# A change to a kernel

A Trainium2 kernel in raw Bass. Each change is traced through the code before it is run; then its result is given, and at the end why.

## The inputs

From the reference program:

~~~python
D_MODEL = 1024
BATCH = 1
SEQ = 256
DEPTH = 2
D_FF = 2816
EPS = 1e-6
NSA_HEADS = 8
NSA_KV_GROUPS = 2
HEAD_DIM = 64
NSA_WIDTH = NSA_HEADS * HEAD_DIM
KV_WIDTH = NSA_KV_GROUPS * HEAD_DIM
CMP_BLOCK = 32
CMP_STRIDE = 16
CMP_HIDDEN = 128
SLC_BLOCK = 64
RATIO = SLC_BLOCK // CMP_STRIDE
SLC_TOP_N = 16
WINDOW = 512
Q_BLOCK = 128
FORCE_BONUS = 1e4
CONV_WIDTH = 512
CONV_K = 3
IN_SIZES = (NSA_WIDTH, 3 * NSA_HEADS, KV_WIDTH, KV_WIDTH, KV_WIDTH, KV_WIDTH,
            KV_WIDTH, KV_WIDTH, CONV_WIDTH, CONV_WIDTH, CONV_WIDTH)
IN_COLS = sum(IN_SIZES)
IN_SPLITS = tuple(int(s) for s in np.cumsum(IN_SIZES)[:-1])
MIX_OUT = NSA_WIDTH + CONV_WIDTH
RWKV_HEAD = 64
RWKV_HEADS = D_MODEL // RWKV_HEAD
DECAY_LORA = 64
AAA_LORA = 64
GATE_LORA = 128
LNX_EPS = 64e-5
DEPTH_2 = 1
MEM_LEN = 256
SSD_HEADS = 16
SSD_HEAD_DIM = 64
SSD_INNER = SSD_HEADS * SSD_HEAD_DIM
SSD_GROUPS = 4
SSD_STATE = 128
SSD_CONV = 4
SSD_CHUNK = 128
ATT_HEADS = 16
ATT_HEAD_DIM = 64
KV_RANK = 256
def setup_inputs(seed=0):
    out = dict(first_inputs(seed))
    for name, value in second_inputs(seed + 1).items():
        if name != "x":
            out[name + "_2"] = value
    for name, value in third_inputs(seed + 2).items():
        if name != "x":
            out[name + "_3"] = value
    return out
def setup_inputs(seed=0):
    import zlib
    import numpy as np
    out = dict(_drawn_inputs(seed))
    spreads = {}
    factors = {'gla_b_gate_3': 3.42, 'gla_norm_3': 35.028, 'kv_norm_3': 23.006, 'swa_sinks_3': 64.0}
    for name, (base, spread) in spreads.items():
        noise = np.random.default_rng([zlib.crc32(name.encode()), seed]).standard_normal(out[name].shape)
        drawn = base * np.exp(spread * noise) if base else spread * noise
        out[name] = __import__('jax').numpy.asarray(drawn.astype(out[name].dtype))
    for name, factor in factors.items():
        out[name] = (out[name] * factor).astype(out[name].dtype)
    return out
~~~

## The kernel

This version passes the check below. Parts that the changes do not touch are left out, as marked.

~~~python
import itertools
from contextlib import ExitStack
import numpy as np
import concourse.bass as bass
from concourse import mybir
P = 128
D = 1024
FF = 2816
NF = FF // P
T1 = 256
T3 = 272
W3 = 320
# ... lines 13 to 33 left out
COLS, NCOL = table(
# ... lines 35 to 37 left out
    + [(f"ln{i}_{s}_2", 8) for i in range(1, 5) for s in "gb"]
# ... lines 39 to 97 left out
def bc(ap, *shape):
    full = list(ap.shape) + list(shape)
    for _ in shape:
# ... lines 101 to 113 left out
    def wait_ge(self, h, v):
        if self.top.get(id(h), 0) < v:
            self.top[id(h)] = v
            self.e.wait_ge(h, v)
# ... lines 118 to 136 left out
    def act(self, o, a, f, **kw):
        return self.e.activation(o, a, f, **kw)
    def mm(self, o, a, b, first=True, final=True, loose=False):
        return self.e.matmul(o, a, b, start=first, stop=final, skip_group_check=loose)
# ... lines 141 to 148 left out
class Weights:
    def __init__(self, K):
        self.K, self.units = K, []
# ... lines 152 to 154 left out
        self.hi_, _ = K.place("hi", NHI * UNIT, F32R)
# ... lines 156 to 158 left out
        self.his, self.before, self.last = [], [], {}
    def add(self, *aps, spare=None, at=()):
        first, at = len(self.units), list(at)
        for i, ap in enumerate(aps):
            w, key = first + i, self.nring % NHI
            if i in at:
                key = id(spare), at.index(i) % len(spare)
                self.his.append(spare[key[1]])
            else:
                self.his.append(self.hi_[:, key * UNIT:(key + 1) * UNIT])
                self.nring += 1
            self.before.append(self.last.get(key))
            self.last[key] = w
            self.units.append(ap)
# ... lines 173 to 184 left out
    def hi(self, act, upto):
        for w in range(self.at_act, min(upto, len(self.units))):
# ... lines 187 to 195 left out
        hi, lo = self.views(w)
        return e.tt(lo, self.raw[:, r:r + UNIT], hi.bitcast(F32), ALU.subtract)
    def lo(self, dve, upto):
        for w in range(self.at_dve, min(upto, len(self.units))):
            if w % 3 != 2:
                self.low(dve, w).then_inc(self.cvl, 1)
            self.at_dve = w + 1
    def lo_pool(self, pool, upto):
        for w in range(self.at_pool, min(upto, len(self.units))):
# ... lines 205 to 214 left out
class K:
    def __init__(self, nc, ctx, d, out):
# ... lines 217 to 220 left out
        self.W = Weights(self)
# ... lines 222 to 231 left out
        self.yT = p3(self.place("yT", 8 * T3)[0][:, :], 8)
# ... lines 233 to 237 left out
        self.small, _ = self.place("small", 464)
# ... lines 239 to 243 left out
    def hold(self, pe, bank, n):
        for _ in range(n):
# ... lines 246 to 261 left out
        def buf(n, *shape):
            v = self.A[:, pos[0]:pos[0] + n]
            pos[0] += n
            assert pos[0] <= self.NA, (pos[0], self.NA)
            if shape:
                names = "abcd"[:len(shape)]
                v = v.rearrange("p (%s) -> p %s" % (" ".join(names), " ".join(names)), **dict(zip(names, shape)))
            return v
# ... lines 270 to 280 left out
    def own(self, name, n):
        i, self.nown = self.nown, self.nown + 1
        if i == len(self.owns):
            self.owns.append(name)
# ... lines 285 to 300 left out
        self.K = K
# ... lines 302 to 305 left out
        K, W = self.K, self.K.W
# ... lines 307 to 323 left out
        K, late = self.K, self.asked
# ... lines 325 to 341 left out
        self.K, self.prev, self.ol = K, prev, K.sem("out")
    def pe(self, pe):
        pass
    def act(self, act):
        for k in range(8):
            self.prev.upd_act(act, k)
# ... lines 348 to 358 left out
    def __init__(self, K, T, mult, add, bank, sq=None):
        self.K, self.T, self.mult, self.add, self.bank = K, T, mult, add, bank
# ... lines 361 to 366 left out
        K, ps = self.K, self.K.ps[self.bank]
# ... lines 368 to 396 left out
        K = self.K
# ... lines 398 to 401 left out
class RmsExit:
    BANK = 6
    COPIED = (3, 5)
    def __init__(self, K, T, down, gain, j, half, over=None, sq=None):
        self.K, self.T, self.down, self.over = K, T, down, over
# ... lines 407 to 413 left out
        K, more = self.K, self.T == T3
        pe.wait_ge(*self.y(0))
        self.norm.sums(pe, [(0, self.pr(0)), (7, self.ysq(7))])
        K.hold(pe, 3, 6 if more else 4)
        self.norm.spread(pe)
        K.hold(pe, 3, 5)
    def act(self, act):
        K, T = self.K, self.T
        for n in range(8):
            act.wait_ge(*self.down.bank(n))
            act.act(self.sq[:, n, 0:T], self.down.ps(n)[:, 0:T], ACT.Square).then_inc(self.ysq.h, 1)
            if n in self.COPIED:
                act.act(K.yT[:, n, 0:T], self.down.ps(n)[:, 0:T], ACT.Copy).then_inc(self.ya.h, 1)
            if n in (1, 4):
                self.K.W.hi(act, self.down.upto(4 + n // 4))
    def added(self, dve, k, j):
        T = self.T
        return dve.tt(self.sq[:, k, 0:T], self.sq[:, k, 0:T], self.sq[:, j, 0:T], ALU.add)
    def dve(self, dve):
        K, T = self.K, self.T
        for n in range(8):
            if n == 6:
                dve.wait_ge(*self.ysq(6))
                dve.turn()
                self.added(dve, 0, 6).then_inc(self.pr.h, 1)
                self.norm.variance(dve, self.over)
            dve.wait_ge(*self.ysq(n))
            if n in (1, 3, 5):
                dve.mark(self.added(dve, n - 1, n))
            if n == 3:
                dve.turn()
# ... lines 445 to 455 stand in the diff
    def x(self, k):
        return self.xu(k)
    def upd_act(self, act, k):
        pass
    def upd_dve(self, dve, k):
        K, T = self.K, self.T
        dve.wait_ge(*self.norm.spr(0))
        if k in self.COPIED:
            dve.wait_ge(*self.ya(self.COPIED.index(k)))
        x, y = K.xT[:, k, 0:T], K.yT[:, k, 0:T]
        dve.mark(dve.stt(y, y, self.gain(k), self.norm.out, ALU.mult, ALU.mult))
        dve.turn()
        dve.tt(x, x, y, ALU.add).then_inc(self.xu.h, 1)
    def upd_pool(self, pool):
        pass
class LayerExit:
    def __init__(self, K, T, down, n, half):
        self.K, self.T, self.down, self.n = K, T, down, n
        self.f = 2.0 if half else 1.0
        self.norm = Norm(K, T, 1.0 / D, self.f * self.f * 1e-5, 6)
        self.y, self.mn, self.yc, self.ysq, self.pr = [
            K.sig(*a) for a in (("y", 8), ("mean", 1), ("yc", 8), ("ysq", 8), ("pair", 3))]
        self.yn, self.xa = K.sig("yn", 8), K.sig("xa", 8)
        self.mean = down.ps(2)
    def means(self, pe):
        K, T = self.K, self.T
        pe.wait_ge(*self.y(2))
        for k in range(8):
            pe.wait_ge(*self.y(k))
            t = pe.mm(self.mean[:, 0:T], K.ones, K.yT[:, k, 0:T], k == 0, k == 7)
# ... lines 486 to 489 left out
        K = self.K
# ... lines 491 to 498 left out
    def act(self, act):
        K, T = self.K, self.T
        K.W.hi(act, self.down.upto(5))
        for k in range(8):
            act.wait_ge(*self.yc(k))
            act.act(K.sq[:, k, 0:T], K.yT[:, k, 0:T], ACT.Square).then_inc(self.ysq.h, 1)
    def dve(self, dve):
        K, T = self.K, self.T
        for n in range(8):
            dve.wait_ge(*self.down.bank(n))
            dve.stt(K.yT[:, n, 0:T], K.xT[:, n, 0:T], ALPHA * self.f, self.down.ps(n)[:, 0:T],
                    ALU.mult, ALU.add).then_inc(self.y.h, 1)
            if n in (2, 4):
                K.W.lo(dve, self.down.upto(3 + n // 2))
        dve.wait_ge(*self.mn(0))
        dve.wait_ge(*self.y(7))
        for k in range(8):
            y = K.yT[:, k, 0:T]
# ... lines 517 to 522 left out
    def pool(self, pool):
        self.K.W.lo_pool(pool, self.down.upto(5))
# ... lines 525 to 527 left out
    def upd_act(self, act, k):
        K, T = self.K, self.T
        act.wait_ge(*self.yn(k))
        act.act(K.xT[:, k, 0:T], K.yT[:, k, 0:T], ACT.Identity,
                bias=K.col(f"ln{self.n}_b_2", k)).then_inc(self.xa.h, 1)
    def upd_dve(self, dve, k):
        K, T = self.K, self.T
        dve.wait_ge(*self.norm.spr(0))
        y = K.yT[:, k, 0:T]
# ... lines 537 to 540 left out
    def __init__(self, K, T, prev, gain, j, kept=True, led=False, bank=4):
        self.K, self.T, self.prev, self.led = K, T, prev, led
# ... lines 543 to 550 left out
        self.var, self.after = K.small[:, 0:3], 4e-6
    def act(self, act):
        K, T = self.K, self.T
        if self.start:
            act.wait_ge(*K.enter.gains())
            for k in range(8):
                self.high(act, k)
            K.W.hi(act, 4)
            K.enter.all(act)
            for k in range(8):
                self.square(act, k)
            return
        self.prev.upd_act(act, 0)
        for k in range(8):
            if k < 7:
                self.prev.upd_act(act, k + 1)
            self.high(act, k)
            self.square(act, k)
# ... lines 569 to 574 left out
        K, T = self.K, self.T
# ... lines 576 to 590 left out
        K, T = self.K, self.T
# ... lines 592 to 594 left out
        K, T = self.K, self.T
# ... lines 596 to 612 left out
class Again(Lazy):
    def __init__(self, K, T, lead, gain, j):
        self.K, self.T, self.prev, self.lead = K, T, lead, lead
# ... lines 616 to 619 left out
    def act(self, act):
        for k in range(8):
            act.wait_ge(*self.lead.done(max(k, 1)))
            self.high(act, k)
        self.lead.empty(act)
# ... lines 625 to 631 left out
    def root(self, pool):
        self.lead.turned(pool, self.rs)
# ... lines 634 to 636 left out
        self.K, self.T, self.prev = K, T, prev
        self.hh, self.hl = K.sig("hh", 8), K.sig("hl", 8)
    def act(self, act):
        K, T = self.K, self.T
        self.prev.upd_act(act, 0)
        for k in range(8):
            if k < 7:
                self.prev.upd_act(act, k + 1)
            act.wait_ge(*self.prev.x(k))
            act.act(K.X[T][0][:, k, 0:T], K.xT[:, k, 0:T], ACT.Copy).then_inc(self.hh.h, 1)
    def dve(self, dve):
        K, T = self.K, self.T
# ... lines 649 to 660 left out
    def __init__(self, K, T, prev, gain, j=0, parts=True):
        self.K, self.T, self.prev, self.parts = K, T, prev, parts
# ... lines 663 to 673 left out
    def act(self, act):
        K, T = self.K, self.T
        for k in range(8):
            self.prev.upd_act(act, k)
            act.wait_ge(*self.prev.x(k))
            act.act(K.sq[:, k, 0:T], K.xT[:, k, 0:T], ACT.Square).then_inc(self.sq.h, 1)
        for k in range(8 * self.parts):
            act.wait_ge(*self.wh(k))
            act.act(K.X[T][0][:, k, 0:T], K.sq[:, k, 0:T], ACT.Copy).then_inc(self.hh.h, 1)
    def dve(self, dve):
        K, T = self.K, self.T
# ... lines 685 to 700 left out
class Down:
    BANKS = (6, 7, 0, 1, 2, 3, 4, 5)
    def __init__(self, K, T, name, src, nk, ready, free=None, spare=()):
        self.K, self.T, self.src, self.nk, self.ready, self.free = K, T, src, nk, ready, free
        self.u = K.W.add(*[K.d[name][j] for j in range(nk)], spare=spare, at=range(nk - len(spare), nk))
        self.after = self.u + nk
# ... lines 707 to 709 left out
    def upto(self, n):
        return min(self.after + n, self.reach)
# ... lines 712 to 716 left out
        K, T, nk = self.K, self.T, self.nk
# ... lines 718 to 732 left out
    def act(self, act):
        for k in range(self.nk - 3):
            self.K.W.hi(act, min(self.u + k + self.ahead, self.upto(3)))
    def dve(self, dve):
        for k in range(self.nk - 3):
            self.K.W.lo(dve, min(self.u + k + self.ahead, self.upto(3)))
    def pool(self, pool):
        for k in range(self.nk - 3):
            self.K.W.lo_pool(pool, min(self.u + k + self.ahead, self.upto(3)))
class Ffn:
    def __init__(self, K, T, wg, wu, wd, entry, exit_):
        self.K, self.T, self.entry = K, T, entry
# ... lines 745 to 750 left out
        self.down = Down(K, T, wd, K.hf[T], NF, self.hfl, lambda n: self.mul(NF - 4 + n // 2), K.spare[T])
# ... lines 752 to 757 left out
        K, T = self.K, self.T
# ... lines 759 to 771 left out
        K, T = self.K, self.T
# ... lines 773 to 777 left out
        K, T = self.K, self.T
# ... lines 779 to 811 left out
    def act(self, act):
        K, T, W, u = self.K, self.T, self.K.W, self.u
        self.entry.act(act)
        W.hi(act, u + 8)
        if self.lazy:
            self.entry.scale(act)
        for j in range(NF):
            tmp = K.tmp[:, j % 4, 0:T]
            if j == 4 and self.lead:
                self.lead.kept(act)
            if self.lazy:
                act.wait_ge(*self.gsc(j))
                act.act(tmp, tmp, ACT.Silu).then_inc(self.sl.h, 1)
            else:
                act.wait_ge(*W.used(u + 2 * j))
                if j > 3:
                    act.wait_ge(*self.hfl(j - 4))
                act.act(tmp, self.pair(j)[0][:, 0:T], ACT.Silu).then_inc(self.sl.h, 1)
            W.hi(act, u + max(2 * j + 6, 8))
            act.wait_ge(*self.mul(j))
            act.act(K.hf[T][0][:, j, 0:T], tmp, ACT.Copy).then_inc(self.hfh.h, 1)
            W.hi(act, u + max(2 * j + 7, 9))
        self.down.act(act)
        self.exit.act(act)
        W.hi(act, self.next + 5)
    def dve(self, dve):
        K, T, W, u = self.K, self.T, self.K.W, self.u
# ... lines 839 to 862 left out
        K, W, u = self.K, self.K.W, self.u
# ... lines 864 to 887 left out
class Param:
    def __init__(self, K, slot, *loads):
        self.K, self.slot, self.loads = K, slot, loads
        self.name = f"par{slot}"
        K.count[self.name] = K.count.get(self.name, 0) + 16 * len(loads)
        self.v = K.count[self.name]
    def view(self, i=0):
        off, w, p0, p1, _ = self.loads[i]
        return self.K.par[p0:p1, self.slot * SLOT + off:self.slot * SLOT + off + w]
    def load(self, pool):
        for i, (_, _, _, _, src) in enumerate(self.loads):
# ... lines 899 to 903 left out
        W = self.K.W
# ... lines 905 to 911 left out
        W = self.K.W
        for k in range(8):
            pe.wait_ge(*high(k))
            for i, bank in enumerate(banks):
                W.need(pe, u + i)
                for j, w in enumerate(W.col(u + i, k)):
                    pe.mm(bank[:, 0:T], w, src[0][:, k, 0:T], k == j == 0, False)
            pe.wait_ge(*low(k))
            for i, bank in enumerate(banks):
                t = pe.mm(bank[:, 0:T], W.col(u + i, k)[0], src[1][:, k, 0:T], False, k == 7)
                if k == 7:
                    t.then_inc(W.done, 1)
class Nsa(Mixer):
    def __init__(self, K, entry, exit_):
        K.begin()
        self.K, self.entry = K, entry
        entry.after = None
        d = K.d
        self.u = K.W.add(*[d["nsa_in"][j] for j in range(20)], *[d["nsa_v"][j] for j in range(2)])
        buf = K.carve(0)
        self.qT = buf(4 * T1, 4, T1)
        self.kD = {s: buf(2 * T1, 2, T1) for s in ("ks", "kw")}
        self.kp = [buf(2 * T1, 2, T1) for _ in range(2)]
        self.V = buf(2 * T1, 2, T1)
        self.gate = buf(2 * 24, 2, 8, 3)
        self.z = buf(4 * 258, 4, 258)
        self.cb = buf(4 * T1, 4, T1)
        self.hid = buf(64, 2, 2, 16)
        self.kcT = buf(16 * 2, 2, 16)
        self.vc2 = buf(2 * 64, 2, 64)
        spare = [K.alias(f"nsas{i}", K.Aat + 4 * (K.start(K.pos[0], WPHASE) + UNIT * i), UNIT)[:, :] for i in range(3)]
# ... lines 943 to 949 stand in the diff
        self.pg = Param(K, 0, (0, 192, 0, P, d["nsa_g"]))
        self.pw = [Param(K, 1, (0, SLOT, 0, P, d["cmp_w1_k"])), Param(K, 0, (0, SLOT, 0, P, d["cmp_w1_v"]))]
        self.ev = Evacs(K, "D" * 22)
        self.fs, self.fx, self.fe, self.fp, self.ft = [K.own(n, 1) for n in ("few", "fewmax", "fewexp", "fewpr", "fewtr")]
        self.fc = K.own("fewkept", 4)
        self.gt, self.gs, self.wf = K.own("gate", 1), K.own("gsig", 1), K.own("gainfold", 1)
        self.gains = COLS["l0_mix_pre_g"][0]
        self.r1, self.r2 = K.rstd[:, 2, 0:T1], K.rstd[:, 0, 0:T1]
        self.cE, self.c1, self.c1g, self.c2, self.ckv = [K.own(n, 2) for n in ("cE", "c1", "c1g", "c2", "ckv")]
        self.cvt, self.chh, self.chl = [K.own(n, 4) for n in ("cvt", "chh", "chl")]
        self.sc, self.mx, self.ex, self.pr, self.tr, self.pta, self.pv, self.oh, self.ol = [
            K.sig(n, 8) for n in ("scores", "rowmax", "exps", "probs", "turned", "pta", "pv", "oh", "ol")]
        self.down = Down(K, T1, "nsa_out", self.mix, 8, lambda k: self.ol(4 + k) if k < 4 else self.chl(k - 4), spare=spare)
        self.exit = exit_(self.down)
        self.next = len(K.W.units)
        self.st = [(K.small[:, 64 * u:64 * u + 4], K.small[:, 64 * u + 16:64 * u + 20]) for u in range(4)]
        self.mx3, self.den3 = [K.small[:, at:at + 16].rearrange("p (m h) -> p m h", m=2) for at in (320, 336)]
    def bank(self, j):
        return self.K.ps[j + 1 if j in (4, 5) else j % 4]
    def pe(self, pe):
        K, W, ps, ev = self.K, self.K.W, self.K.ps, self.ev
        src = K.X[T1]
        self.first(pe, self.u, ps[0:4], src, T1, self.entry.hh, self.entry.hl)
        self.entry.norm.sums(pe, [(0, self.entry.pr(0))])
        wg = p3(self.pg.view(), 8)
        pe.wait_ge(*self.wf(0))
        for m in range(2):
            for k in range(8):
# ... lines 978 to 1023 left out
        K = self.K
# ... lines 1025 to 1033 left out
        K, m, u = self.K, w // 4, w % 4
# ... lines 1035 to 1049 left out
        K = self.K
# ... lines 1051 to 1065 left out
                t = pe.tr(self.few_bank(i)[0:15, h * P:(h + 1) * P], self.S3[:, i // 2, i % 2 * 4 + h, 0:15],
                          self.K.ident)
        t.then_inc(self.ft.h, 1)
    def few_bank(self, i):
        return self.K.ps[(2, 3, 5, 6)[i]]
    def turn(self, pe, w):
        K, m, u = self.K, w // 4, w % 4
        pe.wait_ge(*self.pr(w))
        if w:
            pe.wait_ge(*self.pta(w - 1))
        else:
            pe.wait_ge(*self.fc(3))
        K.hold(pe, 5, 2)
        for r in range(2):
            h, b = 2 * u + r, K.ps[5 + r]
            for x in range(2):
                for c in range(m + 1):
                    at = (x * (m + 1) + c) * P
                    t = pe.tr(b[:, at:at + P], self.S[:, h, x, c * P:(c + 1) * P], K.ident)
        t.then_inc(self.tr.h, 1)
    def values(self, pe, w):
        K, m, u = self.K, w // 4, w % 4
        gr = u // 2
        pe.wait_ge(*self.pta(w))
        if w > 1:
            pe.wait_ge(*self.ol(w - 2))
        for r in range(2):
            h = 2 * u + r
# ... lines 1094 to 1100 stand in the diff
    def out(self, w):
        return self.K.ps[(7, 4)[w % 2]][:, 0:P]
    def act(self, act):
        K, W, ps, ev = self.K, self.K.W, self.K.ps, self.ev
        self.entry.act(act)
        W.hi(act, self.u + 7)
        self.entry.scale(act)
        act.wait_ge(*self.gt(0))
        for m in range(2):
            t = act.act(self.gate[:, m].rearrange("p b c -> p (b c)"), ps[4][:, m * 24:m * 24 + 24], ACT.Sigmoid,
                        scale=self.entry.norm.r[:, m:m + 1])
        t.then_inc(self.gs.h, 1)
        for j in range(4, 22):
            act.wait_ge(*W.used(self.u + j))
            W.hi(act, self.u + j + 6)
            if j in (10, 13):
                s = (10, 13).index(j)
                act.wait_ge(*self.c1(s))
                act.act(self.hid[:, s, :, 0:15], ps[6][:, 0:30].rearrange("p (g n) -> p g n", g=2),
                        ACT.Gelu_apprx_tanh).then_inc(self.c1g.h, 1)
            if j > 16:
                self.conv_hi(act, j - 17)
            if j == 20:
                act.wait_ge(*self.fx(0))
                s = self.S3[:, :, :, 0:15]
                act.act(s, s, ACT.Exp).then_inc(self.fe.h, 1)
        act.wait_ge(*self.ft(0))
        for i in range(4):
# ... lines 1129 to 1141 stand in the diff
        self.exit.act(act)
        W.hi(act, self.next + 5)
    def conv_hi(self, act, c):
        if c < 4:
            act.wait_ge(*self.cvt(c))
            act.act(self.mix[0][:, 4 + c, 0:T1], self.K.tmp[:, c, 0:T1], ACT.Copy).then_inc(self.chh.h, 1)
    def exps(self, act, w):
        m, u = w // 4, w % 4
        nk = P * (m + 1)
        mx, den = self.st[u]
        act.wait_ge(*self.mx(w))
        for r in range(2):
            h = 2 * u + r
            for x in range(2):
                s = self.S[:, h, x, 0:nk]
                i = 2 * r + x
                t = act.act(s, s, ACT.Exp, bias=mx[:, i:i + 1], accum_out=den[:, i:i + 1])
        t.then_inc(self.ex.h, 1)
# ... lines 1160 to 1167 stand in the diff
        K, W, ps, ev = self.K, self.K.W, self.K.ps, self.ev
        self.entry.dve(dve)
        K.enter.have(dve)
        dve.mark(dve.e.memset(self.z[:, :, 0:2], 0.0))
        W.lo(dve, self.u + 6)
        dve.wait_ge(*self.entry.rs(0))
        dve.mark(dve.tt(self.r2, self.r1, self.r1, ALU.mult))
        for j in range(22):
            dve.wait_ge(*W.used(self.u + j))
            p = self.bank(j)
            if j < 4:
                dve.stt(self.qT[:, j, :], p[:, 0:T1], 0.125, self.r1, ALU.mult, ALU.mult).then_inc(ev.h(j), 1)
            elif j in (4, 5):
                k = self.kp[j - 4]
                for i in range(2):
                    rows, r = p[64 * i:64 * i + 64, :], self.r1[64 * i:64 * i + 64, :]
                    dve.tt(k[0:64, i, 0:T1], rows[:, 0:T1], r, ALU.mult)
                    t = dve.tt(k[64:128, i, 0:T1 - 1], rows[:, 1:T1], r[:, 1:T1], ALU.mult)
                t.then_inc(ev.h(j), 1)
                self.blocks(dve, j - 4)
            elif j in (6, 7):
                k = self.kD[("ks", "kw")[j - 6]]
                for i in range(2):
                    rows, r = p[64 * i:64 * i + 64, 0:T1], self.r1[64 * i:64 * i + 64, :]
                    dve.tt(k[0:64, i, :], rows, r, ALU.mult)
                    t = dve.tt(k[64:128, i, :], rows, r, ALU.mult)
                t.then_inc(ev.h(j), 1)
            elif 8 <= j < 12:
# ... lines 1196 to 1201 left out
            elif j == 21:
                for m in range(2):
                    dve.ts(self.V[:, m, :], ps[m][:, 0:256], self.entry.norm.r[:, m:m + 1], None,
# ... lines 1205 to 1230 left out
        K = self.K
# ... lines 1232 to 1239 left out
        K = self.K
# ... lines 1241 to 1249 left out
        K, z, t = self.K, self.z, self.K.tmp[:, c, 0:T1]
# ... lines 1251 to 1268 left out
        K = self.K
# ... lines 1270 to 1295 left out
    def rowmax(self, dve, w):
        K, m, u = self.K, w // 4, w % 4
        nk = P * (m + 1)
        mx, _ = self.st[u]
# ... lines 1300 to 1310 left out
    def probs(self, dve, w):
        m, u = w // 4, w % 4
        nk = P * (m + 1)
        _, den = self.st[u]
# ... lines 1315 to 1327 left out
        W = self.K.W
# ... lines 1329 to 1346 left out
class Rwkv(Mixer):
    C0 = float(np.exp(np.float64(-0.5)))
    EVERY, HOPS, NB, NS = 5, 23, 8, 5
    def __init__(self, K, entry, exit_):
        K.begin()
        self.K, self.entry = K, entry
# ... lines 1353 to 1362 left out
        W = 12288
# ... lines 1364 to 1368 left out
        hf, lf, y, sq, tmp = [flat(v) for v in (K.Hf, K.Lf, K.yT, K.sq, K.tmp)]
# ... lines 1370 to 1406 left out
        self.down = Down(K, T1, "l1_w_o", K.X[T1], 8, lambda q: self.tl(q // 2), spare=spare)
# ... lines 1408 to 1412 left out
    def reg(self, buf, i):
        m, _, cs = self.at(i)
# ... lines 1415 to 1436 left out
        K, W = self.K, self.K.W
# ... lines 1438 to 1455 left out
        K, ps = self.K, self.K.ps
# ... lines 1457 to 1493 left out
        K, ps = self.K, self.K.ps
# ... lines 1495 to 1633 left out
    def upto(self, n):
        return self.u + 5 + (3 * n // 5 if n < 16 else n - 6 if n < 19 else 13 + (n - 19) // 2)
    def act(self, act):
        W = self.K.W
        self.entry.act(act)
        for n in range(16):
            self.mix_hi(act, n)
            W.hi(act, self.upto(n))
        self.evacs(act, 0, self.k)
        for n in range(16, 19):
            W.hi(act, self.upto(n))
        for q in range(8):
            self.mix_hi(act, 16 + q)
            W.hi(act, self.upto(19 + q))
            if q == 3:
                self.evacs(act, 1, self.r)
        for j, (w, f) in enumerate(((64, ACT.Tanh), (64, ACT.Copy), (128, ACT.Sigmoid))):
            act.wait_ge(*self.l1(j))
            act.act(self.lT[0:w, j, :], self.K.ps[j][0:w, 0:T1], f).then_inc(self.lt.h, 1)
        W.hi(act, self.u + 21)
        for e in range(8):
            j, m, h = 1 - e // 4, e // 2 % 2, e % 2
            act.wait_ge(*self.l2(e))
            act.act((self.lw, self.a)[j][:, m, h * 512:(h + 1) * 512], self.sbank(e)[:, :],
                    ACT.Sigmoid).then_inc(self.sg.h, 1)
            W.hi(act, self.u + e + 22)
            if e < 2:
                act.wait_ge(*self.kq(e))
                act.act(self.sc[:, e, :], self.kk[:, e, :], ACT.Square).then_inc(self.ks.h, 1)
            if e == 3:
                act.wait_ge(*self.kn(0))
                act.act(self.ss, self.ss, ACT.Sqrt).then_inc(self.kr.h, 1)
        self.evacs(act, 2, self.v)
        self.ticks(lambda i, s: self.act_hop(act, i, s))
        self.down.act(act)
        self.exit.act(act)
        W.hi(act, self.next + 5)
# ... lines 1671 to 1681 left out
        K, ps, C0 = self.K, self.K.ps, self.C0
# ... lines 1683 to 1724 left out
    def dve(self, dve):
        K, W, T = self.K, self.K.W, T1
        self.entry.dve(dve)
        K.enter.have(dve)
        h, xx = K.sq, K.yT
# ... lines 1730 to 1733 left out
        for n in range(16):
# ... lines 1735 to 1739 left out
            W.lo(dve, self.upto(n))
        self.mix_lo(dve, 15)
        self.evac_dve(dve, 0, self.k)
        for j in range(3):
# ... lines 1744 to 1747 left out
            W.lo(dve, self.upto(16 + j))
        for q in range(8):
            self.mix_part(dve, 16 + q)
            W.lo(dve, self.upto(19 + q))
# ... lines 1752 to 1762 left out
    def mix_part(self, dve, n):
        K, q = self.K, n % 8
        dve.stt(K.tmp[:, q % 4, 0:T1], K.yT[:, q, 0:T1], K.col("l1_mu", (2, 0, 3)[n // 8] * 8 + q), K.sq[:, q, 0:T1],
# ... lines 1766 to 1769 left out
        K, q = self.K, n % 8
        hi, lo = self.xm[n // 8]
# ... lines 1772 to 1780 left out
        W = self.K.W
# ... lines 1782 to 1815 left out
        K, ps = self.K, self.K.ps
# ... lines 1817 to 1908 left out
        W = self.K.W
# ... lines 1910 to 1930 left out
        K = self.K
# ... lines 1932 to 1979 left out
class Hybrid(Mixer):
    def __init__(self, K, entry, exit_):
        K.begin()
        K.hybrid = self
        self.K, self.entry = K, entry
# ... lines 1985 to 1988 left out
        buf = K.carve(K.start(0, PHASE))
# ... lines 1990 to 2001 left out
        self.V = at(a3 + 2048, 2048, a=2)
        self.S = K.A[:, a3 + 4096:a3 + 6144].rearrange("p (w r t) -> p w r t", w=4, r=2)
        self.cT = at(a6, 512, a=2)
        self.cR = [K.over(f"cR{i}", a6 + 512 * (1 + i), 2, T1) for i in range(2)]
        self.PT = K.A[:, a6 + 1536:a6 + 2560].rearrange("p (w r c t) -> p w r c t", w=2, r=2, c=2)
# ... lines 2007 to 2041 left out
        self.s1, self.mx, self.ex, self.pr, self.tr, self.pta, self.pv, self.oh, self.ol = [
            K.sig(x, n) for x in ("scores", "rowmax", "exps", "probs", "turned", "pta", "pv", "oh", "ol")]
        self.ga, self.gs = sg("hy_gatt", 8), sg("hy_gsig", 1)
        self.datt = Down(K, T1, "w_proj_att_2", self.oT, 8, lambda k: self.ol(8 + k))
        self.mm, self.ma, self.mh, self.ml = [sg("hy_" + x, 8) for x in ("mm", "ma", "mh", "ml")]
        spare = [K.alias(f"hys{i}", K.Aat + 4 * (K.start(a3 + 2048, WPHASE) + UNIT * i), UNIT)[:, :] for i in range(3)]
        self.down = Down(K, T1, "w_out_2", self.mp, 8, self.ml, free=self.mm, spare=spare)
# ... lines 2049 to 2057 left out
        K, W, ps, ev = self.K, self.K.W, self.K.ps, self.ev
# ... lines 2059 to 2128 left out
        K, ps = self.K, self.K.ps
# ... lines 2130 to 2151 left out
    def first_state(self, pe):
        pe.wait_ge(*self.bte(0))
        pe.wait_ge(*self.xsd(0))
        for hf in range(2):
            for q in range(2):
                gr = 2 * hf + q
                t = pe.mm(self.K.ps[2 + hf][:, q * 256:(q + 1) * 256], self.Bt[:, gr * P:(gr + 1) * P],
                          self.xds[:, gr * 256:(gr + 1) * 256])
# ... lines 2160 to 2162 left out
    def group(self, pe, n):
        m, gr = n // 4, n % 4
        tc = slice(m * P, (m + 1) * P)
        G, L, _ = self.gbanks(n)
# ... lines 2167 to 2174 left out
        pe.wait_ge(*self.sx(12 + gr))
        pe.mm(G[:, 0:P], self.BC[:, gr, tc], self.BC[:, 4 + gr, tc])
        for r in range(4):
            h = 4 * gr + r
            t = pe.mm(L[:, r * P:(r + 1) * P], self.av[:, m, h:h + 1].broadcast_to([P, P]), self.K.c("tri128"))
        t.then_inc(self.g0.h, 1)
    def heads(self, pe, n):
        m, gr = n // 4, n % 4
        out, sl = self.gbanks(n)[2], n % 2
        pe.wait_ge(*self.gld(n))
        if m:
            pe.wait_ge(*self.csp(gr))
        if n > 1:
            pe.wait_ge(*self.gy(n - 2))
        for r in range(4):
            h, o, c = 4 * gr + r, 64 * (r % 2), r // 2 * P
# ... lines 2191 to 2195 left out
        K = self.K
# ... lines 2197 to 2204 left out
        K = self.K
# ... lines 2206 to 2211 left out
    def c_sums(self, pe):
        K = self.K
        pe.wait_ge(*self.cq(0))
        for q in range(2):
            t = pe.mm(K.ps[5][:, 0:T1], K.ones, K.yT[:, q, 0:T1], q == 0, q == 1)
# ... lines 2217 to 2227 left out
        W, ps = self.K.W, self.K.ps
# ... lines 2229 to 2244 left out
        W, ps = self.K.W, self.K.ps
# ... lines 2246 to 2261 left out
        K, m, u = self.K, w // 8, w % 8
# ... lines 2263 to 2274 left out
        K, m, u = self.K, w // 8, w % 8
# ... lines 2276 to 2288 left out
    def values(self, pe, w):
        K, m, u = self.K, w // 8, w % 8
# ... lines 2291 to 2295 left out
        for r in range(2):
            h = 2 * u + r
            for c in range(m + 1):
                t = pe.mm(K.ps[6][64 * r:64 * r + 64, 0:P], self.V[:, c, h * 64:h * 64 + 64], self.PT[:, w % 2, r, c, :],
                          c == 0, c == m)
        t.then_inc(self.pv.h, 1)
    def act(self, act):
        K, W, ps, ev = self.K, self.K.W, self.K.ps, self.ev
# ... lines 2304 to 2307 left out
        for j in range(43):
# ... lines 2309 to 2362 left out
            if j == 34:
                act.wait_ge(*ev(33))
                act.act(K.yT[:, 0:2, 0:T1], self.cT, ACT.Square).then_inc(self.cq.h, 1)
# ... lines 2366 to 2391 left out
        for i in range(4):
            m, h = i // 2, i % 2
            act.wait_ge(*(self.uv(i) if i < 3 else W.used(self.u2 + 11)))
            act.act(self.V[:, m, h * 512:(h + 1) * 512], ps[4 + i][:, :], ACT.Copy).then_inc(self.uve.h, 1)
# ... lines 2396 to 2398 left out
        for i in range(22):
            if i > 5:
                w = i - 6
                act.wait_ge(*self.pv(w))
# ... lines 2403 to 2406 left out
            if 3 < i < 20:
# ... lines 2408 to 2410 left out
                act.act(self.PT[:, w % 2, :, 0:m + 1, :], ps[4 + w % 2][:, 0:n * P].rearrange(
# ... lines 2412 to 2447 left out
    def dve(self, dve):
        K, W, ps, ev = self.K, self.K.W, self.K.ps, self.ev
# ... lines 2450 to 2453 left out
        for j in range(43):
# ... lines 2455 to 2488 left out
            if 20 < j < 29:
                n = j - 21
                m, gr = n // 4, n % 4
                tc = slice(m * P, (m + 1) * P)
                dve.wait_ge(*self.g1(n))
                for q in range(2):
                    k = 2 * gr + q
# ... lines 2496 to 2587 left out
        K = self.K
# ... lines 2589 to 2602 left out
        K, u, v = self.K, self.uu[:, j % 4, :], self.K.tmp[:, j % 4, 0:T1]
# ... lines 2604 to 2610 left out
    def decay(self, dve, n):
        K, m, gr = self.K, n // 4, n % 4
        G, L, _ = self.gbanks(n)
# ... lines 2614 to 2618 left out
        for r in range(4):
            h = 4 * gr + r
# ... lines 2621 to 2634 left out
    def pick(self, dve):
        K = self.K
# ... lines 2637 to 2639 left out
        for m in range(2):
            nk = P * (m + 1)
            dve.mark(dve.ts(self.sel[:, m, 0:nk], al[m], -1e29, BIG, ALU.is_lt, ALU.mult))
            cur.append(self.sc[:, m, 0:nk])
# ... lines 2644 to 2664 left out
    def rowmax(self, dve, w):
        K, m, u = self.K, w // 8, w % 8
        nk = P * (m + 1)
        mx, _ = self.st[w % 4]
        S = self.S[:, w % 4, :, 0:nk]
# ... lines 2670 to 2679 left out
    def probs(self, dve, w):
        nk = P * (w // 8 + 1)
        _, den = self.st[w % 4]
# ... lines 2683 to 2689 left out
    def pool(self, pool):
        K, W = self.K, self.K.W
# ... lines 2692 to 2697 left out
        for j in range(42):
            W.lo_pool(pool, self.u + j + 6)
            if 22 < j < 27:
                gr = j - 23
                pool.wait_ge(*self.cse(gr))
                pool.wait_ge(*self.sx(12 + gr))
                cs = self.CS[:, gr % 2]
                pool.tt(cs, cs, bc_mid(self.BC[:, 4 + gr, P:T1], 4), ALU.mult).then_inc(self.csp.h, 1)
# ... lines 2706 to 2719 left out
class Mem(Mixer):
    def __init__(self, K, entry, exit_):
        K.begin()
        self.K, self.entry = K, entry
# ... lines 2724 to 2731 left out
        buf = K.carve(0)
        self.qT, self.kT, self.V = buf(2048, 8, T1), buf(2048, 8, T1), buf(2048, 2, 1024)
        self.S, self.PT = buf(2048, 8, T1), buf(2048, 8, 2, P)
# ... lines 2735 to 2738 left out
        self.sc, self.mx, self.ex, self.pr, self.tr, self.pta, self.pv, self.oh, self.ol = [
            K.sig(x, 8) for x in ("scores", "rowmax", "exps", "probs", "turned", "pta", "pv", "oh", "ol")]
        self.down = Down(K, T1, "w_mo", K.X[T1], 8, lambda k: self.ol(k // 2 * 2 + 1), spare=spare)
# ... lines 2742 to 2746 left out
        K, W, ps, ev = self.K, self.K.W, self.K.ps, self.ev
# ... lines 2748 to 2800 left out
    def values(self, pe, w):
# ... lines 2802 to 2805 left out
        for i in range(2):
            for c in range(2):
                t = pe.mm(self.K.ps[w % 4][:, i * P:(i + 1) * P], self.V[:, c, (2 * h + i) * P:(2 * h + i + 1) * P],
                          self.PT[:, w, c, :], c == 0, c == 1)
        t.then_inc(self.pv.h, 1)
    def act(self, act):
        K, W, ps, ev = self.K, self.K.W, self.K.ps, self.ev
        if not self.early:
            self.early_act(act)
        for j in range(17):
            if j == 2:
                self.entry.act(act)
            if j < 16:
                act.wait_ge(*W.used(self.u + j))
                p = self.bank(j)[:, 0:T1]
                if j < 8:
                    t = act.act(self.kT[:, j, :], p, ACT.Copy)
                else:
                    t = act.act(self.qT[:, j - 8, :], p, ACT.Copy, scale=1.0 / 16)
                t.then_inc(ev.h(j), 1)
                W.hi(act, self.u + j + 6)
            if j > 9 and j % 2 == 0:
                for w in (j - 10, j - 9):
                    mx, den = self.st[w]
                    act.wait_ge(*self.mx(w))
                    act.act(self.S[:, w, :], ps[2 + w % 2][:, 0:T1], ACT.Exp, bias=mx, accum_out=den).then_inc(self.ex.h, 1)
        for w in range(8):
            act.wait_ge(*self.tr(w))
            act.act(self.PT[:, w], ps[w % 2][:, 0:T1].rearrange("p (c t) -> p c t", c=2), ACT.Copy).then_inc(self.pta.h, 1)
            W.hi(act, self.u + 16 + w + 6)
        for m in range(2):
            act.wait_ge(*(self.vf(1) if m == 0 else W.used(self.u + 23)))
            act.act(self.V[:, m, 512:1024], ps[5 + 2 * m][:, :], ACT.Copy).then_inc(self.va.h, 1)
        for w in range(8):
            h, m = w // 2, w % 2
            act.wait_ge(*self.pv(w))
            act.act(K.X[T1][0][:, 2 * h:2 * h + 2, m * P:(m + 1) * P], ps[w % 4][:, 0:T1].rearrange("p (i t) -> p i t", i=2),
                    ACT.Copy).then_inc(self.oh.h, 1)
        self.down.act(act)
        self.exit.act(act)
        W.hi(act, self.next + 5)
    def dve(self, dve):
        K, W, ps = self.K, self.K.W, self.K.ps
# ... lines 2849 to 2866 left out
        for m in range(2):
            dve.wait_ge(*self.vf(2 * m))
            dve.cp(self.V[:, m, 0:512], ps[4 + 2 * m][:, :]).then_inc(self.ve.h, 1)
# ... lines 2870 to 2890 left out
    def rowmax(self, dve, w):
        mx, _ = self.st[w]
        dve.wait_ge(*self.sc(w))
        dve.redneg(mx, self.K.ps[2 + w % 2][:, 0:T1], ALU.max).then_inc(self.mx.h, 1)
    def probs(self, dve, w):
        _, den = self.st[w]
# ... lines 2897 to 2902 left out
        K, W = self.K, self.K.W
# ... lines 2904 to 2916 left out
        self.K, self.prev = K, prev
        self.pm = Param(K, 0, (0, P, 0, P, K.d["meta_tokens_3"]))
        self.mc = K.sig("metac", 1)
        K.T = T3
# ... lines 2921 to 2927 left out
    def act(self, act):
        pass
    def dve(self, dve):
        K = self.K
# ... lines 2932 to 2949 left out
class Gla(Mixer):
    CH = ((2, 0, 16), (0, 0, 64), (0, 64, 64), (1, 0, 64))
    def __init__(self, K, entry, exit_):
        K.begin()
        self.K, self.entry = K, entry
        d, sg, T = K.d, K.own, T3
        self.gains = COLS["norm_gains_3"][0] + 16
        entry.after = 1e-6
# ... lines 2958 to 2960 left out
        buf = K.carve(0)
        self.q, self.k, self.gk, self.eb, self.en = [buf(4 * T, 4, T) for _ in range(5)]
# ... lines 2963 to 2965 left out
        self.S = [x.rearrange("p (h c) -> p h c", h=4)
                  for x in (buf(1024), flat(self.gk)[:, 0:1024], flat(K.tmp)[:, 0:1024], flat(self.en)[:, 0:1024])]
        y = flat(K.yT)
# ... lines 2969 to 2985 left out
        self.down = Down(K, T, "gla_out", self.mix, 8, lambda k: self.ol(k // 2), free=lambda n: (
            self.osa(2), self.osa(3), self.ev(22), self.ev(23), self.ac(3), self.ob(3), self.on(3), self.on(3))[n], spare=spare)
# ... lines 2988 to 2990 left out
        K, ps, ev, T = self.K, self.K.ps, self.ev, T3
# ... lines 2992 to 3028 left out
        K = self.K
# ... lines 3030 to 3093 left out
    def act(self, act):
        K, W, ps, T = self.K, self.K.W, self.K.ps, T3
        self.entry.act(act)
        for j in range(4):
            self.evac(act, j, ps[j])
        W.hi(act, self.u + 7)
        self.entry.scale(act)
        self.values(act, 0)
        for j in range(4, 24):
            if j < 8 and j != 6:
                self.evac(act, j, ps[j % 2])
            W.hi(act, self.u + j + 6)
            if j == 5:
                self.gates(act)
                self.evac(act, 6, ps[0])
                self.gates_ln(act)
            if j == 9:
                self.values(act, 1)
            if j == 10:
                act.wait_ge(*self.d2(0))
                act.act(self.eb, self.en, ACT.Exp, scale=1.0 / 16).then_inc(self.d3.h, 1)
            if j == 11:
                act.wait_ge(*self.d4(0))
                act.act(self.gk, self.gk, ACT.Exp, scale=1.0 / 16).then_inc(self.d5.h, 1)
                act.act(self.en, self.en, ACT.Exp, scale=-1.0 / 16).then_inc(self.d6.h, 1)
            if j == 12:
                self.silu(act, 0)
                self.silu(act, 1)
            if j == 16:
                for m, c, n in TILES:
                    act.wait_ge(*self.kt(m))
                    act.act(self.ke[0:n, m, :], ps[2 + m][0:n, :], ACT.Copy).then_inc(self.kte.h, 1)
            if 19 < j:
                self.scaled(act, j - 20)
            if j in (21, 23):
                self.silu(act, 2 + (j - 21) // 2)
            if 20 < j:
                self.part(act, j - 21)
            if 18 < j < 23:
                self.squares(act, j - 19)
        self.part(act, 3)
        self.down.act(act)
        self.exit.act(act)
        W.hi(act, self.next + 5)
# ... lines 3138 to 3336 left out
class Rope:
    def __init__(self, K, n, name, sig, T):
        self.K, self.T = K, T
        self.qs, self.rm, self.t1, self.t2 = [sig(name + "_" + s, n) for s in ("in", "rot", "cos", "sin")]
# ... lines 3341 to 3351 left out
class Shared(Mixer):
    def __init__(self, K, entry):
# ... lines 3354 to 3358 left out
        self.kD, self.V = K.kD3, K.V3 = buf(4 * T, 4, T), buf(768, 3, 256)
# ... lines 3360 to 3400 left out
    def act(self, act):
        self.entry.act(act)
# ... lines 3403 to 3406 left out
    def kept(self, act):
# ... lines 3408 to 3410 left out
        act.act(self.V[0:16, 2, :], K.ps[5][0:16, 0:256], ACT.Copy, scale=r[0:16, 2:3]).then_inc(self.v0.h, 1)
        for m in range(2):
            act.act(self.V[:, m, :], K.ps[4][:, m * 256:(m + 1) * 256], ACT.Copy, scale=r[:, m:m + 1])
        act.wait_ge(*self.v0(0))
        act.act(self.V[32:48, 2, :], self.V[0:16, 2, :], ACT.Copy).then_inc(self.va.h, 1)
# ... lines 3416 to 3439 left out
    def turned(self, pool, rs):
        pool.wait_ge(*rs(0))
        pool.tt(self.cos, self.K.c("cos"), self.K.rstd[:, 2, 0:T3], ALU.mult).then_inc(self.tc.h, 1)
        pool.wait_ge(*self.tc(0))
        for j in range(2):
            self.rope.pool(pool, j, self.fm[:, j, :], self.t1[:, j, :], self.cos)
# ... lines 3446 to 3453 left out
class Swa(Mixer):
    SINK = (144, 159)
    def __init__(self, K, entry, exit_):
# ... lines 3457 to 3464 left out
        self.PT = buf(4 * 256, 4, 256)
        self.PN, self.PB = [buf(2 * 256, 2, 256) for _ in range(2)]
# ... lines 3467 to 3472 left out
        self.kD, self.V = K.kD3, K.V3
# ... lines 3474 to 3477 left out
        self.sc, self.mx, self.ex, self.pr, self.tr, self.pta, self.pv, self.oh, self.ol = [
            K.sig(x, 16) for x in ("scores", "rowmax", "exps", "probs", "turned", "pta", "pv", "oh", "ol")]
# ... lines 3480 to 3545 left out
    def values(self, pe, w):
# ... lines 3547 to 3556 left out
        for r in range(2):
            out, c = self.out(w)[64 * r:64 * r + 64, :], slice(r * P, (r + 1) * P)
            if m:
                pe.mm(out, self.V[:, 0, kv], self.PB[:, u % 2, c], True, False)
                pe.mm(out, self.V[:, 1, kv], self.PN[:, u % 2, c], False, False)
            else:
                pe.mm(out, self.V[:, 0, kv], self.PT[:, w % 4, c], True, False)
            o = 32 * r
            t = pe.mm(out, self.V[o:o + 16, 2, kv], self.PM[o:o + 16, w % 4, :], False, True)
        t.then_inc(self.pv.h, 1)
    def act(self, act):
        K, W, ps, T = self.K, self.K.W, self.K.ps, T1
        self.entry.act(act)
        for j in range(4):
            self.query(act, j, ps[j])
        for i in range(24):
            if i > 6 and i - 7 < 16:
                w = i - 7
                act.wait_ge(*self.pv(w))
                act.act(self.mix[0][:, w // 2, w % 2 * P:(w % 2 + 1) * P], self.out(w), ACT.Copy).then_inc(self.oh.h, 1)
            if 3 < i < 20:
                w = i - 4
                act.wait_ge(*self.tr(w))
                if w > 3:
                    act.wait_ge(*self.pv(w - 4))
                act.act(self.PT[:, w % 4, :], ps[4][:, 0:256], ACT.Copy)
                act.act(self.PM[0:48, w % 4, :], ps[4][0:48, 256:384], ACT.Copy).then_inc(self.pta.h, 1)
            if 0 < i < 17:
                self.exps(act, i - 1)
            if i % 2 and 4 < i < 12:
                self.query(act, (i + 3) // 2, ps[7])
        self.down.act(act)
        self.exit.act(act)
        W.hi(act, self.next + 5)
# ... lines 3591 to 3639 left out
    def masked(self, e, u, to, mask, done):
        e.wait_ge(*self.pta(2 * u + 1))
        if u > 1:
            e.wait_ge(*self.pv(2 * u - 3))
        e.tt(to[:, u % 2, :].rearrange("p (r t) -> p r t", r=2),
             self.PT[:, (2 * u + 1) % 4, :].rearrange("p (r t) -> p r t", r=2),
             bc_mid(self.K.c(mask), 2), ALU.mult).then_inc(done.h, 1)
    def rowmax(self, dve, w):
        K, m = self.K, w % 2
        mx, _ = self.st[w]
# ... lines 3650 to 3661 left out
    def probs(self, dve, w):
        _, den = self.st[w]
# ... lines 3664 to 3697 left out
def build(K, stages):
# ... lines 3699 to 3737 left out
    for i in stages:
        made.append(plan[i](exit_of(made[-1])))
    return made, Store(K, exit_of(made[-1]))
def program(nc, arrays, stages):
    d = {n: nc.dram_tensor("in_" + n, a.shape, F32, kind="ExternalInput").ap() for n, a in arrays.items()}
    out = nc.dram_tensor("out_0", (D // P, P, T1), F32, kind="ExternalOutput").ap()
    with ExitStack() as ctx:
# ... lines 3745 to 3760 left out
        def _(_):
# ... lines 3762 to 3764 left out
        def _(_):
# ... lines 3766 to 3770 left out
        def _(_):
# ... lines 3772 to 3776 left out
        def _(_):
# ... lines 3778 to 3782 left out
        def _(_):
# ... lines 3784 to 3873 left out
~~~

## The check

Each version is built for the chip and then run in the instruction-level simulator with its race detector on. The run must end, and the outputs must be finite and agree with the reference within bounds. A version can fail by a data race, a semaphore race, a deadlock, NaN or inf, wrong values, a read of memory that it has not written, or a refusal by the build. The simulator fills memory that was never written with NaN and refuses most reads of bytes that still belong to an earlier tile.

## Change 1, to the kernel above

~~~diff
--- before.py
+++ after.py
@@ -445,11 +445,12 @@
                 dve.mark(self.added(dve, 0, 2))
             if n not in self.COPIED:
                 dve.cp(K.yT[:, n, 0:T], self.down.ps(n)[:, 0:T]).then_inc(self.y.h, 1)
-            if n in (2, 4):
-                self.K.W.lo(dve, self.down.upto(3 + n // 2))
+            if n == 2:
+                self.K.W.lo(dve, self.down.upto(4))
             if n == 5:
                 dve.turn()
                 dve.mark(self.added(dve, 0, 4))
+        self.K.W.lo(dve, self.down.upto(5))
     def pool(self, pool):
         self.K.W.lo_pool(pool, self.down.upto(5))
         self.norm.power(pool)
@@ -943,7 +944,8 @@
         self.S = buf(16 * T1, 8, 2, T1)
         self.S3 = buf(16 * 16, 2, 8, 16)
         self.E = buf(960, 2, 16, 2, 15)
-        self.PT = buf(4 * 4 * P, 4, 4, P)
+        self.PT = [buf(8 * P, 2, 4, P) for _ in range(2)]
+        self.PT.append(K.yT.rearrange("p k t -> p (k t)")[:, 0:8 * P].rearrange("p (r c t) -> p r c t", r=2, c=4))
         self.PC = buf(16 * P, 2, 8, P)
         self.mix = (K.sqR[T1], K.over("nsal", K.start(K.pos[0], PHASE), 8, T1))
         buf(2048 + ROW // 4)
@@ -1094,7 +1096,7 @@
             out = self.out(w)[64 * r:64 * r + 64, :]
             for x in range(2):
                 for c in range(m + 1):
-                    pe.mm(out, self.V[:, c, x * P + gr * 64:x * P + gr * 64 + 64], self.PT[:, w % 2 * 2 + r, x * (m + 1) + c, :],
+                    pe.mm(out, self.V[:, c, x * P + gr * 64:x * P + gr * 64 + 64], self.PT[w % 3][:, r, x * (m + 1) + c, :],
                           x == 0 and c == 0, False)
             t = pe.mm(out, self.vc2[0:15, gr, :], self.PC[0:15, m, h, :], False, True)
         t.then_inc(self.pv.h, 1)
@@ -1129,13 +1131,13 @@
             act.act(self.PC[0:15, i // 2, i % 2 * 4:i % 2 * 4 + 4, :],
                     self.few_bank(i)[0:15, :].rearrange("p (h t) -> p h t", h=4), ACT.Copy).then_inc(self.fc.h, 1)
         for i in range(14):
+            if 3 < i < 12:
+                self.turned(act, i - 4)
             if i > 5:
                 w = i - 6
                 act.wait_ge(*self.pv(w))
                 act.act(self.mix[0][:, w % 4, w // 4 * P:(w // 4 + 1) * P], self.out(w),
                         ACT.Copy).then_inc(self.oh.h, 1)
-            if 3 < i < 12:
-                self.turned(act, i - 4)
             if 0 < i < 9:
                 self.exps(act, i - 1)
         self.down.act(act)
@@ -1160,8 +1162,10 @@
     def turned(self, act, w):
         n = 2 * (w // 4 + 1)
         act.wait_ge(*self.tr(w))
+        if w > 2:
+            act.wait_ge(*self.pv(w - 3))
         for r in range(2):
-            t = act.act(self.PT[:, w % 2 * 2 + r, 0:n, :],
+            t = act.act(self.PT[w % 3][:, r, 0:n, :],
                         self.K.ps[5 + r][:, 0:n * P].rearrange("p (n r) -> p n r", n=n), ACT.Copy)
         t.then_inc(self.pta.h, 1)
     def dve(self, dve):
~~~

### Trace

1. The hunks, in order.
 - `RmsExit.dve`: the call `W.lo(dve, upto(5))` moves from n == 4 to after the loop over n. `upto(4)` at n == 2 stays. It touches weight ring slots and `cvl`.
 - `Nsa.__init__`: `PT` was one arena buffer of 4*4*P. It becomes two arena buffers of 8*P, and a third view of 1024 columns over `K.yT`.
 - `Nsa.values`: the moving operand is now `PT[w % 3][:, r, ...]`.
 - `Nsa.act`: `turned(i - 4)` now comes before the wait on `pv(i - 6)` and the copy to `mix[0]`.
 - `Nsa.turned`: adds `pv(w - 3)` for w > 2, and the destination becomes `PT[w % 3][:, r, 0:n, :]`.

2. Does every weight unit of VectorE's share still get its low part? `lo` runs `for w in range(self.at_dve, ...)` and moves `at_dve` forward. The n == 2 call reaches upto(4), since 3 + 2//2 = 4. The n == 4 call reached upto(5), since 3 + 4//2 = 5. The tail call reaches the same bound, so the order of units and the count on `cvl` are unchanged. One unit is only done later.

3. Can the delay close a cycle? Between n == 4 and the tail, VectorE waits for `ysq(5)`, `ysq(6)`, `ysq(7)` and whatever `norm.variance` waits on. ScalarE gives `ysq(5)` after `W.hi(act, upto(5))` at n == 4. That `hi` needs the raw data of unit after+4 and a free slot. A raw or hi slot is freed by a unit at least one ring earlier. The delayed unit is after+4 itself, and all units before it are lowered by n == 2. So `hi` does not need the moved `lo`.
 TensorE in this exit does `sums` on `pr(0)` and `ysq(7)`, then `spread`. Neither reads a unit of the next stage. Pool runs `lo_pool(upto(5))`, which takes the units with w % 3 == 2, and then `power`. Its dependence on `hi` is met by ScalarE at n == 4. The bodies of `hi` and `lo_pool` are partly left out, but no printed line ties them to the moved unit's low part.

4. Does the move disturb `mark`/`turn` pairs? At n == 5 `dve.turn()` covers the mark of `added(n - 1, n)`, followed by the marked add into index 0. At n == 6 another `turn` precedes `added(dve, 0, 6)`. The removed `lo` sat before n == 5, and no `turn` depended on it. The tail `lo` is followed by `upd_dve`, which waits for `spr(0)`. `W.low` writes ring slots, not `yT` or `sq`. This closes.

5. Arena size: before 16*128 = 2048 columns, now 2*1024 = 2048. `PC`, `nsal` and the last `buf` start where they did. `spare` is computed before `S`, so it is unmoved.
 The third view: `K.yT` is `p3(..., 8)` over 8*272 = 2176 columns, contiguous. It flattens, and 0:1024 is in bounds. The split r=2, c=4 leaves t = 128. Each row is 4*128 columns, the same as `buf(8 * P, 2, 4, P)`.
 `yT` is also a matmul operand in `LayerExit.means` (`pe.mm(..., K.ones, K.yT[:, k, 0:T], ...)`), so reading it from TensorE is legal. It is SBUF, and ScalarE may write it.

6. Is every element that `values` reads written? For w = 0 to 3, m = 0 and n = 2. The write covers indices 0:2 and the read index is x*1 + 0, so 0 or 1. For w = 4 to 7, m = 1 and n = 4. The read index is x*2 + c, so 0 to 3. Slots by w are 0,1,2,0,1,2,0,1. Writer and reader both use w % 3, and r picks the same row. No unwritten read.

7. Is a slot overwritten while TensorE still reads it? `turned(3)` writes slot 0, last read by `values(0)`. It waits for `pv(0)`, attached to the last matmul of `values(0)`. Matmuls complete in program order, as the Trainium skill's TensorE page says, so the increment covers both r. `turned(5)` writes `yT` after `pv(2)`. `turned(7)` writes slot 1 after `pv(4)`. w = 0, 1, 2 have no earlier reader within the loop. The old double-buffer guard, `pv(w - 2)` placed before `turned(w)`, is no longer needed with three slots.

8. The first write to `yT` is `turned(2)` at i = 6. Who used `yT` before? The entry's previous exit does `stt(y, y, ...)` and `tt(x, x, y).then_inc(self.xu.h)` on VectorE, and ScalarE copies for n = 3, 5. `Lazy.act` calls `prev.upd_act` for every k before the scores exist. `turned(2)` waits for `tr(2)`, which follows `pr(2)` from VectorE, issued long after the updates. ScalarE's own earlier copies were consumed by those updates. Ordered.
 Could Nsa itself hold data in `yT`? The printed Nsa lines use `K.tmp`, `K.small`, `K.rstd`, `K.sqR` and the arena. Lines 1205 to 1295 are left out in part, and no printed line places data in `yT`.

9. The next users of `yT` are in the exit: ScalarE `ACT.Copy` for n = 3, 5 after `down.bank(n)`, and VectorE `cp` after `ysq(n)`, itself after `down.bank(n)`. The last reader of the yT slot is `values(5)`, ahead of the down matmuls on TensorE, whose completion is in order. Ordered.

10. Can the swap in the ScalarE loop deadlock? At i, ScalarE now waits for `tr(i-4)` before giving `oh(i-6)`. Put w = i - 4: `tr(w)` must not need `oh(w-2)`. `turn(w)` waits for `pr(w)` and `pta(w-1)`, and `pta(w-1)` came at i-1. TensorE may have `values(w-1)` queued first. It waits for `ol(w-3)`, hence `oh(w-3)`, given at i-1. `values(w)`, which needs `ol(w-2)`, also needs `pta(w)`, so it cannot stand before `turn(w)`.
 `pr(w)` needs `ex(w)`, given at i = w + 1. The one remaining route is VectorE waiting on `oh(w-2)` before `probs(w)`. The VectorE loop is left out, so this stays open. The exponentials are three iterations ahead of the turn, which makes such an order unlikely.

11. The new wait `pv(w-3)` against the old order: the old ScalarE passed `pv(w-2)` before `turned(w)`. TensorE could therefore issue `values(w-2)`, and with it `values(w-3)`, without `pta(w)`. `values(w-3)` needs `ol(w-5)`, whose `oh(w-5)` comes at i = w + 1. No cycle.

12. Did the lost order protect a bank? `values(w)` writes bank 7 or 4 and explicitly waits for `ol(w - 2)`, which follows the copy `oh(w-2)` out of that bank. Banks 5 and 6 are rewritten by `turn(w)`, and its `K.hold(pe, 5, 2)` comes after `pta(w-1)`. At the tail, `oh(6)` and `oh(7)` have no `turned` beside them, so the hand-over to `Down` is as before.

13. Weighing: slots, indices, sizes and waits close. The riskiest new access is ScalarE's write of probabilities into `K.yT`. It is closed before by `tr(2)` behind `pr(2)`, and between uses by ScalarE's wait for `pv(w - 3)`. What remains is the unseen VectorE order and any unseen `yT` use in Nsa. A pass is forecast.

Verdict before the run: it passes the check (chance of passing: 86 in 100).

### Result

The version passed the check. It also gave the right result on a Trainium2 chip.

## Why change 1 passed

A near version failed with a data race:

~~~text
RaceCondition: Single-core race (core 0)
WRITE(arena_72) without proper synchronization with prior op READ(arena_72) which is PE instruction #2270, but this WRITE is only synchronized with PE instructions through #2269.
Prior Instruction I-17084 :  PE Matmult out=[dt.float32@ps_set+3584:[[4096, 64], [1, 128]]] in=[dt.float32@arena_72_set+11224:[[18432, 128], [1, 128]], dt.float32@arena_72_set+3072:[[18432, 128], [1, 64]]] start_tensor_calc=True stop_tensor_calc=False tile_size=(128, 64) tile_position=(0, 0) 
[cut]
~~~

From that version to this one:

~~~diff
--- before.py
+++ after.py
@@ -945,5 +945,6 @@
         self.S3 = buf(16 * 16, 2, 8, 16)
         self.E = buf(960, 2, 16, 2, 15)
-        self.PT = buf(4 * 4 * P, 4, 4, P)
+        self.PT = [buf(8 * P, 2, 4, P) for _ in range(2)]
+        self.PT.append(K.yT.rearrange("p k t -> p (k t)")[:, 0:8 * P].rearrange("p (r c t) -> p r c t", r=2, c=4))
         self.PC = buf(16 * P, 2, 8, P)
         self.mix = (K.sqR[T1], K.over("nsal", K.start(K.pos[0], PHASE), 8, T1))
@@ -1096,5 +1097,5 @@
             for x in range(2):
                 for c in range(m + 1):
-                    pe.mm(out, self.V[:, c, x * P + gr * 64:x * P + gr * 64 + 64], self.PT[:, w % 2 * 2 + r, x * (m + 1) + c, :],
+                    pe.mm(out, self.V[:, c, x * P + gr * 64:x * P + gr * 64 + 64], self.PT[w % 3][:, r, x * (m + 1) + c, :],
                           x == 0 and c == 0, False)
             t = pe.mm(out, self.vc2[0:15, gr, :], self.PC[0:15, m, h, :], False, True)
@@ -1162,6 +1163,8 @@
         n = 2 * (w // 4 + 1)
         act.wait_ge(*self.tr(w))
+        if w > 2:
+            act.wait_ge(*self.pv(w - 3))
         for r in range(2):
-            t = act.act(self.PT[:, w % 2 * 2 + r, 0:n, :],
+            t = act.act(self.PT[w % 3][:, r, 0:n, :],
                         self.K.ps[5 + r][:, 0:n * P].rearrange("p (n r) -> p n r", n=n), ACT.Copy)
         t.then_inc(self.pta.h, 1)
~~~

The place most easily broken is reuse of the turned probabilities. Moving `self.turned(act, i - 4)` ahead of `act.wait_ge(*self.pv(w))` removes the wait on `pv(w - 2)` that protected two slots. In the near version `turned(2)` writes slot 0 with no wait on `values(0)`.

The message fits. Its matmul writes `ps_set+3584`, bank 7, starts a group at `tile_position=(0, 0)`, and reads `arena_72` at 11224. Summing the `buf` calls from `qT` through `E` gives 11224, the start of `PT`, and `V` starts at 3072. So the read is slot 0, r = 0, in `values(0)` or `values(4)`; the write is likely `turned(2)` (the message does not name it). It is synchronized only through PE #2269, likely the end of the turn that `tr` signals.

Here `PT[w % 3]` sends `turned(2)` to `K.yT`, and `turned(3)`, the first reuse, comes behind the wait for `pv(0)` that ScalarE already made at i = 6, before the copy to `mix[0]`; the call `act.wait_ge(*self.pv(w - 3))` names the same value and adds no further wait. `pv` is attached to the last matmul of `values`, and the Trainium skill's TensorE page says matmuls complete in program order. The deciding rule, that a write must be ordered after the last read of its bytes, comes from the message; the wait comes from the code.

The trace in hindsight. The forecast was right. Step 7 decided it: slot 0 is rewritten first by `turned(3)`, behind `pv(0)`, and it names the old guard `pv(w - 2)` that the moved call left behind. Recounted: 2 × 1024 = 2048 arena columns as before; `yT` has 2176 columns; its slot serves w = 2 and 5. Step 10 rested on the left-out VectorE loop and called a bad order unlikely; step 8 rested on unseen Nsa lines for other uses of `yT`; step 3 rested on partly unseen `hi` and `lo_pool` bodies. The passing run settles all three for the simulator, and the correct result on the chip agrees.

To carry over. When a buffer's write is moved ahead of a wait that served another purpose, find which slot's last reader that wait covered, and check that the new slot count and explicit wait name the same reader at the first reuse.
